# A change to a kernel

A Trainium2 kernel in raw Bass. Each change is traced through the code before it is run; then its result is given, and at the end why.

## The inputs

From the reference program:

~~~python
D_MODEL = 1024
BATCH = 1
SEQ = 512
DEPTH = 2
DEC_BATCH = 8
DEC_SEQ = 8
PAST_LEN = 256
PAGE_SIZE = 128
HEAD_DIM = 64
N_MOBA_HEADS = 4
N_SWA_HEADS = 4
SWA_GROUPS = ((128, 1), (512, 4), (2048, 16))
N_SWA_GROUPS = len(SWA_GROUPS)
N_ATTN_HEADS = N_MOBA_HEADS + N_SWA_GROUPS * N_SWA_HEADS
ATTN_IN = 3 * N_ATTN_HEADS * HEAD_DIM
ATTN_OUT = (N_MOBA_HEADS + N_SWA_HEADS) * HEAD_DIM
MOBA_BLOCK = 256
MOBA_TOPK = 3
Q_BLOCK = 128
ROPE_THETA = 10000.0
GLA_HEADS = 4
GLA_DK = D_MODEL // 2 // GLA_HEADS
GLA_DV = D_MODEL // GLA_HEADS
GLA_RANK = 16
GLA_TAU = 16.0
GLA_CHUNK = 64
GLA_IN = 2 * GLA_HEADS * GLA_DK + 2 * GLA_HEADS * GLA_DV
D_FF = 2816
CONV_W = 3
N_EVEN = (DEPTH + 1) // 2
N_ODD = DEPTH // 2
DN_ALPHA = (2.0 * DEPTH) ** 0.25
DN_BETA = (8.0 * DEPTH) ** -0.25
LN_EPS = 1e-5
RMS_EPS = 1e-6
kernel_name = "moba_dilated_gla_convffn_deepnorm_step"
~~~

The reference program's inputs, by name, type and shape:

~~~text
x_prompt: float32 [1, 512, 1024]
x_sample: float32 [8, 8, 1024]
cache_moba_kv: float32 [1, 20, 128, 2, 4, 64]
state_swa0_kv: float32 [1, 8, 128, 2, 4, 64]
state_swa1_kv: float32 [1, 8, 256, 2, 4, 64]
state_swa2_kv: float32 [1, 8, 256, 2, 4, 64]
state_gla: float32 [1, 8, 4, 128, 256]
state_ffn_conv: float32 [2, 8, 2, 5632]
page_table: int32 [8, 2]
attn_w_in: float32 [1, 1024, 3072]
attn_w_out: float32 [1, 512, 1024]
gla_w_in: float32 [1, 1024, 3072]
gla_w_a1: float32 [1, 1024, 16]
gla_w_a2: float32 [1, 16, 512]
gla_b_a: float32 [1, 512]
gla_norm_g: float32 [1, 256]
gla_w_out: float32 [1, 1024, 1024]
ln_mix_g: float32 [2, 1024]
ln_mix_b: float32 [2, 1024]
ffn_w_up: float32 [2, 1024, 5632]
ffn_conv_w: float32 [2, 3, 5632]
ffn_conv_b: float32 [2, 5632]
ffn_w_down: float32 [2, 2816, 1024]
ln_ffn_g: float32 [2, 1024]
ln_ffn_b: float32 [2, 1024]
~~~

## The kernel

This version passes the check below. Parts that the changes do not touch are left out, as marked.

~~~python
from contextlib import ExitStack
import concourse.bass as bass
from concourse import mybir
F32 = mybir.dt.float32
F32R = mybir.dt.float32r
I32 = mybir.dt.int32
U8 = mybir.dt.uint8
ALU = mybir.AluOpType
ACT = mybir.ActivationFunctionType
AXX = mybir.AxisListType.X
P = 128
D = 1024
KD = D // P
NP = 512
SEQS, T_NEW = 8, 8
NS = SEQS * T_NEW
NT = NP + NS
TILES = [(0, P), (P, P), (2 * P, P), (3 * P, P), (NP, NS)]
NTILE = len(TILES)
PQ = NP // P
HALF = 512
SPLIT = NT // 2
PRE = NP - SPLIT
HD = 64
# ... lines 25 to 28 left out
SIDE = 2 * SEQS + 4
UP_RUNS = [(1, 0), (0, 0), (1, 1), (0, 1)]
TAIL = 2 + 2 * SEQS
# ... lines 32 to 35 left out
GH, GK, GV = 4, 128, 256
NLEV = 7
# ... lines 38 to 43 left out
NBLK = 7
# ... lines 45 to 49 left out
UNIT = 2048
UNITS = ([("attn_in", c, NTILE) for c in range(12)] + [("attn_out", c, NTILE) for c in range(2)]
# ... lines 52 to 55 left out
UNIT_NO = {(k, c): n for n, (k, c, _) in enumerate(UNITS)}
STEPS_BEFORE = [sum(s for _, _, s in UNITS[:n]) for n in range(len(UNITS) + 1)]
# ... lines 58 to 86 left out
def decayed_of(m):
    h, l = divmod(m, NLEV + 1)
    return None if l == NLEV else h * NLEV + l
LEVEL_STEPS = GH * (NLEV + 1)
# ... lines 91 to 99 left out
class Count:
    def __init__(self, sem):
        self.sem, self.n = sem, 0
    def one(self):
        self.n += 1
        return 1
def build_program(nc, io):
    with ExitStack() as ctx:
        def sb(name, shape, dt=F32):
            return ctx.enter_context(nc.sbuf_tensor(name, shape, dt))
        def sem(name):
            return ctx.enter_context(nc.semaphore(name))
        SBUF_FIRST = 16512
        def at_place(name, shape, first, dt=F32):
            return nc.alloc_sbuf_tensor_at(name, shape, dt, offset=SBUF_FIRST + 4 * first)
# ... lines 115 to 120 left out
        w_lo = at_place("w_lo", [P, 2, UNIT], 23552, F32R)
        ident = at_place("ident", [P, P], 27648)
        ln_stats = at_place("ln_stats", [P, NTILE, 2, 6], 27776)
        ln_mv = at_place("ln_mv", [P, NTILE, 2], 27840)
        ln_sd = at_place("ln_sd", [P, NTILE, 2], 27856)
        eps_ln = at_place("eps_ln", [P, 2], 27872)
        page_ids = at_place("page_ids", [1, 16], 27880, I32)
        arena = at_place("arena", [P, 24592], 27904)
# ... lines 129 to 135 stand in the diff
        xTh = xh_reg[:, :].rearrange("p (k n) -> p k n", k=KD)
        xTl = xl_reg[:, :].rearrange("p (k n) -> p k n", k=KD)
        def cut(region, at, n):
            return region[:, at:at + n]
# ... lines 140 to 152 stand in the diff
        small = cut(arena, 19712, 216)
        mx = small[:, 0:64].rearrange("p (n g) -> p n g", g=4)
# ... lines 155 to 184 left out
        g_v = cut(arena, 0, 5120).rearrange("p (t c) -> p t c", t=NTILE)
        g_r = cut(arena, 5120, 5120).rearrange("p (t c) -> p t c", t=NTILE)
        g_q = cut(arena, 10240, GH * NT).rearrange("p (h n) -> p h n", h=GH)
# ... lines 188 to 191 left out
        att = [cut(arena, at, NT) for at in (18304, 18880, 20064, 20640)]
        from_start = [lev_e[:, i] for i in range(2)]
# ... lines 194 to 200 left out
        g_rs = g_small[:, 20:40].rearrange("p (t h) -> p t h", t=NTILE)
        g_ba = g_small[:, 40:44]
        g_norm = cut(arena, 19776, GV)
# ... lines 204 to 209 left out
        g_qb = pair_of(0, NT)
# ... lines 211 to 213 left out
        g_qz = [x[:, 0:SEQS * NS].rearrange("p (s n) -> p s n", s=SEQS) for x in qz_places]
        g_qz_own = [x.rearrange("p (s n) -> p s n", s=SEQS)[:, :, 0:T_NEW] for x in qz_places]
        g_kz = [x.rearrange("p (s n) -> p s n", s=SEQS) for x in pair_of(4736, SEQS * P)]
        g_state = pair_of(6784, GV)
        g_sst = [x.rearrange("p (s n) -> p s n", s=SEQS)
                 for x in (cut(gla_side, 7296, SEQS * GV), cut(arena, 21560, SEQS * GV))]
        squares = cut(gla_side, 9344, GV)
        gb_of = [gb, gb, cut(arena, 10240, 2 * D).rearrange("p (a c) -> p a c", a=2), gb]
        x_loaded = [sem(f"x_loaded{t}") for t in range(NTILE)]
# ... lines 223 to 232 left out
        steps = sem("steps")
        turned = sem("turned")
        turned_out = sem("turned_out")
        vec = sem("vec")
# ... lines 237 to 253 left out
        sc_done = sem("sc_done")
        so_scaled = sem("so_scaled")
# ... lines 256 to 262 stand in the diff
        ln_root = sem("ln_root")
        ln_done = sem("ln_done")
# ... lines 265 to 276 left out
        s_state_out = [sem(f"s_state_out{i}") for i in range(2)]
        decays = sem("decays")
# ... lines 279 to 281 left out
        gates = sem("gates")
# ... lines 283 to 285 left out
        lev_zero = sem("lev_zero")
        lev_diff = sem("lev_diff")
        lev_exp = sem("lev_exp")
        lev_ready = sem("lev_ready")
# ... lines 290 to 292 left out
        go_done = sem("go_done")
        gs_done = sem("gs_done")
        sq_done = sem("sq_done")
        go_read = sem("go_read")
        gs_read = sem("gs_read")
        y_ready = sem("y_ready")
# ... lines 299 to 306 left out
        BATCH_BEFORE_SAMPLE = UP0 + 4 * sum(P_BATCH) + PQ
# ... lines 308 to 312 left out
        BATCH_O = [UP0 + 4 * sum(P_BATCH[:qi + 1]) + qi for qi in range(PQ)]
        LO_BATCHES = ([b for b in range(TURNS_X)] + BATCH_O
# ... lines 315 to 320 stand in the diff
        block = ctx.enter_context(nc.Block())
        def unit_source(n):
            kind, c, _ = UNITS[n]
            if kind in ("attn_in", "gla_vr", "gla_out"):
                w = {"attn_in": io["attn_w_in"], "gla_vr": io["gla_w_in"], "gla_out": io["gla_w_out"]}[kind][0]
# ... lines 326 to 335 left out
            src = w[k0 * P:(k0 + kn) * P, c0:c0 + cn].rearrange("(k p) c -> p k c", p=P)
            dst = raw[:, n % 2, 0:unit_width(n)].rearrange("p (k c) -> p k c", k=kn)[:, :, 0:cn]
            return [(dst[:, a:a + kn // 2, :], src[:, a:a + kn // 2, :]) for a in (0, kn // 2)]
# ... lines 339 to 341 left out
        def _(sp):
            def load_unit(n):
                if n >= 2:
# ... lines 345 to 354 stand in the diff
            sp.dma_start(page_ids[:, :], io["page_table"].rearrange("s (g o) -> o (s g)", o=1)).then_inc(pages_loaded, 16)
            for n in range(2, 14):
                load_unit(n)
            sp.wait_ge(turned, TURNS_X)
            sp.dma_start(s_mask, io["sample_masks"][:, 0, :]).then_inc(smask_loaded, 16)
            sp.wait_ge(pages_loaded, 16)
            def cache_rows(s, what):
                def to(b, n):
                    return k_stage[s % 2][:, b:b + n, :] if what == 0 else values_of[s][:, b:b + n, :]
                done = k_cached[s % 2] if what == 0 else v_cached[s // 4]
                if what == 0 and s >= 2:
                    sp.wait_ge(turned, keys_turned(s - 2))
                for pg in range(2):
                    page = sp.value_load(page_ids[0:1, 2 * s + pg:2 * s + pg + 1], min_val=0,
                                         max_val=io["cache_moba_kv"].shape[1] - 1)
                    src = io["cache_moba_kv"][0, bass.ds(page, 1), :, what].rearrange("o r h d -> r o (h d)")
                    sp.dma_start(to(pg, 1), src).then_inc(done, 16)
                for g in range(3):
                    src = io[f"state_swa{g}_kv"][0, s, :, what].rearrange("(b r) h d -> r b (h d)", r=P)
                    sp.dma_start(to(CACHE_BLOCK[g + 1], GROUP_PAST[g + 1] // P), src).then_inc(done, 16)
            for s in range(2):
                cache_rows(s, 0)
            sp.wait_ge(steps, STEPS_BEFORE[12])
            for s in range(4):
                cache_rows(s, 1)
            for g in range(3):
                rows = io[f"state_swa{g}_kv"].shape[2]
                sp.dma_start(io[f"swa{g}_s"][0, :, 0:rows - T_NEW].rearrange("s r a h d -> s (r a h d)"),
                             io[f"state_swa{g}_kv"][0, :, T_NEW:rows].rearrange("s r a h d -> s (r a h d)")).then_inc(kv_stored, 16)
            for s in range(2, SEQS):
                cache_rows(s, 0)
                if s in (4, 5):
                    sp.wait_ge(turned, BATCH_O[PQ - 1] + 1)
                    cache_rows(s, 1)
            sp.wait_ge(s_read, 16 * 4 + 4)
            sp.dma_start(s_mask, io["sample_masks"][:, 1, :]).then_inc(smask_loaded, 16)
# ... lines 391 to 399 stand in the diff
                                 .rearrange("q o c -> q (o c)")).then_inc(gb_loaded, 16)
            def ffn_up(l):
                for a, (r0, rn, src) in enumerate((
                        (0, 2 * SEQS, io["state_ffn_conv"][l].rearrange("s r c -> (s r) c")),
                        (2 * SEQS, 3, io["ffn_conv_w"][l]),
                        (2 * SEQS + 3, 1, io["ffn_conv_b"][l:l + 1, :]))):
                    sp.dma_start(side[r0:r0 + rn, :], src).then_inc(side_loaded, 16)
                base = UNIT_NO[(f"up{l}", 0)]
                with sp.Fori(0, NJ // 2) as i:
                    for u in range(2):
                        sp.wait_ge(lo_done, i * 2 + (base + u - 1))
                        slot = (base + u) % 2
                        place = raw[:, slot, :].rearrange("p (v k c) -> p v k c", v=2, k=KD)
                        for v in range(2):
                            src = (io["ffn_w_up"][l].rearrange("(k p) c -> p k c", p=P)
                                   [:, :, bass.ds((i * 2 + u) * P + v * DFF, P)])
                            sp.dma_start(place[:, v, :, :], src).then_inc(raw_loaded[slot], 16)
# ... lines 417 to 458 left out
        def _(pe):
# ... lines 460 to 569 left out
            def sample_values(tile):
# ... lines 571 to 579 left out
                for merged in range(2):
# ... lines 581 to 583 left out
                    for i in mine:
# ... lines 585 to 589 left out
                        for s4 in range(4):
                            rows = slice(32 * s4, 32 * s4 + 32)
                            mm = pe.matmul(ps[rows, 4, cols], pT[:, i, rows], values_of[4 * tile + s4][:, cb, :], start=False,
# ... lines 593 to 597 left out
                for j in range(4):
                    mm = pe.transpose(ps[:, 7, j * P:(j + 1) * P], o_tok[:, j * P:(j + 1) * P], ident[:, :])
                mm.then_inc(so_turned, 1)
            turn_keys(0)
            pe.wait_ge(qz_ready, 1)
            for s in range(SEQS):
# ... lines 604 to 606 left out
                pe.wait_ge(turned_out, keys_turned(s))
                if s4 == 0:
                    pe.wait_ge(s_read, 64 + 4 * tile)
                for g in range(4):
                    rows = slice(32 * s4, 32 * s4 + 32)
                    past = GROUP_PAST[g]
                    for pair in range(2):
                        b = pair * NBLK + CACHE_BLOCK[g]
                        pe.matmul(ps[rows, g, 0:past], qz[:, 2 * g + pair, s].rearrange("p h q -> p (h q)"),
                                  kcT[s % 2][:, b:b + past // P, :].rearrange("p b c -> p (b c)"),
                                  start=pair == 0, stop=pair == 1, tile_position=(0, 32 * s4))
                    for pair in range(2):
                        mm = pe.matmul(ps[rows, g, past:past + NS], qz[:, 2 * g + pair, s].rearrange("p h q -> p (h q)"),
                                       qkT[:, 8 + 2 * g + pair, NP:NT],
                                       start=pair == 0, stop=pair == 1, tile_position=(0, 32 * s4))
# ... lines 622 to 628 stand in the diff
                for v in range(2):
                    turn([(j * SIDE, side[0:SIDE, (v * NJ + j) * P:(v * NJ + j + 1) * P]) for j in range(NJ)])
            def products_before_norm(stage, groups, before_tile=None):
                sums = norm_sums(stage)
                for c, t in norm_steps(stage):
                    n = NORM_UNITS[stage][c]
                    half, g = divmod(c, len(groups(0)))
                    k0, kn = groups(c)[g]
                    unit_here(n)
                    if stage % 2 == 0 and (c, t) == norm_steps(stage)[-5]:
                        turn_sides(stage // 2)
                    if before_tile is not None:
                        before_tile(c, t)
# ... lines 642 to 648 stand in the diff
                    turn_x(t)
            def run_here(m, stage, first_batch):
# ... lines 651 to 659 left out
            def ffn(l):
# ... lines 661 to 673 left out
                def turn_tail(j, u, first):
# ... lines 675 to 677 left out
                    for v in range(2):
                        mm = pe.transpose(ps[0:TAIL, TURN[u], v * P:v * P + P], tl[:, u, v, :], ident[:, :])
# ... lines 680 to 734 left out
            def level_products(m):
# ... lines 736 to 742 left out
                for c in range(PQ):
                    mm = pe.matmul(ps[:, TURN[m % 2], c * P:(c + 1) * P], kk[:, c * P:(c + 1) * P], qq[:, c * P:(c + 1) * P],
                                   start=True, stop=True)
                mm.then_inc(lev_prod, 1)
                if LEV_WITH_SAMPLE[l]:
                    if m:
                        pe.wait_ge(lev_read, levels_done(m - 1))
                    pe.matmul(ps[0:NS, 7, 0:NS], kk[:, NP:NT], qq[:, NP:NT], start=True, stop=True).then_inc(lev_prod, 1)
            for i in range(8):
# ... lines 752 to 754 left out
                for t in range(NTILE):
# ... lines 756 to 759 left out
                    if 0 <= m < LEVEL_STEPS:
# ... lines 761 to 763 left out
            def turn_keys_of(h):
                pe.wait_ge(kz_ready, 3 * h + 1)
                turn([(c * P, g_kb[h % 2][:, c * P:(c + 1) * P]) for c in range(PQ)])
# ... lines 767 to 775 stand in the diff
                pe.wait_ge(turned_out, BATCH_GLA + 2 * h + 2)
                for c in range(PQ):
# ... lines 778 to 802 stand in the diff
                        turn_keys_of(h + 1)
                    state_product(h, PQ + s, g_kz[par][0:NS, s, :], vv)
            def turn_y(t):
                r0, n = TILES[t]
                pe.wait_ge(y_ready, t + 1)
                for half in range(2):
                    turn([(j * P, g_r[0:n, t, (half * 4 + j) * P:(half * 4 + j + 1) * P]) for j in range(4)])
# ... lines 810 to 821 left out
        def _(act):
            batch = Count(turned_out)
            def take(dst, src_view, wait_more=None):
                act.wait_ge(turned, batch.n + 1)
# ... lines 826 to 831 left out
            def split_hi(n):
                act.wait_ge(raw_loaded[n % 2], 16 * LOADS * (n // 2 + 1))
                if n >= 2:
                    act.wait_ge(steps, freed(n - 2))
                a = unit_width(n)
                act.activation(w_hi[:, n % 2, 0:a], raw[:, n % 2, 0:a], ACT.Copy).then_inc(hi_done, 1)
# ... lines 838 to 886 left out
            def sample_probs(tile):
# ... lines 888 to 892 left out
                if tile:
                    act.wait_ge(spv_done, tile)
                for b0 in range(0, len(KEY_BLOCKS), 4):
                    blocks = KEY_BLOCKS[b0:b0 + 4]
                    full = [b[1] for b in blocks]
                    act.wait_ge(turned, batch.n + 1)
                    bank = TURN[batch.n % 2]
                    for j, kn in enumerate(full):
                        ins = act.activation(pT[0:kn, b0 + j, :], ps[0:kn, bank, j * P:(j + 1) * P], ACT.Copy)
                    ins.then_inc(turned_out, batch.one())
            take_keys(0)
            for s in range(SEQS):
                if s + 1 < SEQS:
# ... lines 906 to 913 stand in the diff
                    n = TILES[t][1]
                    act.wait_ge(ln_var, stage * NTILE + t + 1)
# ... lines 916 to 918 left out
                    if t == 3 and stage < 3:
                        split_hi(NORM_UNITS[stage][-1] + 1)
# ... lines 921 to 928 left out
            def ffn(l):
# ... lines 930 to 932 left out
                def copy_up(j, u, first):
                    slot = (base + u + 1) % 2
                    act.wait_ge(raw_loaded[slot], (j - u) * 16 + 32 * ((base + u + 1) // 2 + 1))
                    act.wait_ge(steps, j * 4 + STEPS_BEFORE[base])
# ... lines 937 to 1013 left out
            for run in range(2):
                ins = act.activation(g_t1[0:16, run * SPLIT:(run + 1) * SPLIT], ps[0:16, (4, 7)[run], 0:SPLIT], ACT.Copy)
            ins.then_inc(fm_read, 1)
# ... lines 1017 to 1021 left out
            act.activation(g_tmp, zz, ACT.Abs).then_inc(gates, 1)
            act.wait_ge(gates, 1)
            act.activation(g_tmp, g_tmp, ACT.Exp, scale=-1.0).then_inc(gates, 1)
            act.wait_ge(gates, 2)
            act.activation(g_tmp, g_tmp, ACT.Ln, bias=1.0).then_inc(gates, 1)
            def decay(m):
                g = decayed_of(m) if m < LEVEL_STEPS else None
                if g is not None:
                    act.wait_ge(lev_diff, g + 1)
                    e = lev_e[:, g % 2, 0:NT if g % NLEV < 3 else NP]
                    act.activation(e, e, ACT.Exp, scale=1.0 / TAU).then_inc(lev_exp, 1)
            for i in range(8):
                c, late = divmod(i, 2)
                for t in range(NTILE):
# ... lines 1036 to 1043 stand in the diff
                    act.wait_ge(steps, steps_at("gla_vr", i, t))
                    dst = (g_v if c < 2 else g_r)[0:n, t, (c % 2) * HALF:(c % 2 + 1) * HALF]
                    act.activation(dst, ps[0:n, t, :], ACT.Copy).then_inc(tok_read, 1)
            split_hi(UNIT_NO[("gla_out", 1)])
            sq = Count(sq_done)
            def decays_of(h):
                if h == 0:
                    act.wait_ge(lev_ready, GH * NLEV)
                elif h >= 2:
                    act.wait_ge(gs_read, (h - 1) * HEAD_STEPS)
                act.activation(from_start[h % 2], g_b[:, h], ACT.Exp, scale=1.0 / TAU).then_inc(decays, 1)
                act.wait_ge(end_diff, h + 1)
                act.activation(to_end, to_end, ACT.Exp, scale=1.0 / TAU).then_inc(decays, 1)
            def take_keys_of(h):
                if h >= 2:
                    act.wait_ge(gs_done, (h - 1) * HEAD_STEPS)
# ... lines 1060 to 1064 left out
            for t in range(NTILE):
                n = TILES[t][1]
                act.activation(g_r[0:n, t, :], g_r[0:n, t, :], ACT.Silu).then_inc(r_gate, 1)
            for h in range(GH):
                for t in range(NTILE):
                    if t == 3 and h + 1 < GH:
                        decays_of(h + 1)
                    n = TILES[t][1]
# ... lines 1073 to 1079 stand in the diff
            act.wait_ge(sq_done, GH * NTILE)
            act.activation(g_rs.rearrange("p t h -> p (t h)"), g_ss.rearrange("p t h -> p (t h)"), ACT.Sqrt,
# ... lines 1082 to 1088 stand in the diff
                split_hi(UNIT_NO[("gla_out", c)] + 1)
            ln_roots(2)
# ... lines 1091 to 1093 left out
        def _(dve):
            vs = Count(vec)
            def settle():
                dve.wait_ge(vec, vs.n)
            dve.memset(eps_ln[:, 0:1], LN_EPS)
            dve.memset(eps_ln[:, 1:2], RMS_EPS).then_inc(vec, vs.one())
            def split_lo(n):
                dve.wait_ge(hi_done, n + 1)
                a = unit_width(n)
                dve.tensor_tensor(w_lo[:, n % 2, 0:a], raw[:, n % 2, 0:a], w_hi[:, n % 2, 0:a].bitcast(F32),
                                  ALU.subtract).then_inc(lo_done, 1)
# ... lines 1105 to 1184 left out
            for tile in range(2):
# ... lines 1186 to 1201 left out
                dve.reciprocal(srd[:, tile, :], sden[:, tile, :]).then_inc(vec, vs.one())
                settle()
                dve.wait_ge(spv_done, tile + 1)
                if tile == 0:
                    dve.wait_ge(turned, BATCH_O[PQ - 1] + 1)
                for merged in range(2):
                    cols = slice(256 * merged, 256 * merged + 256)
                    dve.tensor_scalar(o_tok[:, cols], ps[:, 4, cols], srd[:, tile, merged:merged + 1], None,
                                      ALU.mult).then_inc(so_scaled, 1)
                dve.wait_ge(so_turned, tile + 1)
                for part in range(2):
                    for merged in range(2):
                        for pair in range(2):
                            for b in range(2):
                                src = (ps[HD * b:HD * b + HD, 7, (2 * merged + pair) * P:(2 * merged + pair + 1) * P]
                                       .rearrange("p (s h q) -> p s h q", s=4, h=4)[:, :, 2 * pair + b, :])
                                t0 = NP + 32 * tile
                                hi, lo = [x[HD * b:HD * b + HD, 2 * merged + pair, t0:t0 + 32].rearrange("p (s q) -> p s q", s=4)
                                          for x in (xTh, xTl)]
                                ins = (dve.tensor_tensor(lo, src, hi.bitcast(F32), ALU.subtract) if part
                                       else dve.tensor_copy(hi, src))
                    if part == 0:
# ... lines 1224 to 1233 stand in the diff
                dve.bn_stats(ln_stats[0:n, t, half, :], z).then_inc(vec, vs.one())
            def normalise(stage, t):
                n = TILES[t][1]
                settle()
                dve.bn_aggr(ln_mv[0:n, t, :], ln_stats[0:n, t, :, :]).then_inc(ln_var, 1)
                dve.wait_ge(ln_var, stage * NTILE + t + 1)
                x = x_tok[0:n, t, :]
                dve.scalar_tensor_tensor(x, x, ln_mv[0:n, t, 0:1], gb_of[stage][0:n, 0, :], ALU.subtract, ALU.mult).then_inc(vec, vs.one())
                dve.wait_ge(ln_root, stage * NTILE + t + 1)
                dve.reciprocal(ln_sd[0:n, t, 1:2], ln_sd[0:n, t, 0:1]).then_inc(vec, vs.one())
                settle()
                dve.scalar_tensor_tensor(x, x, ln_sd[0:n, t, 1:2], gb_of[stage][0:n, 1, :], ALU.mult, ALU.add).then_inc(ln_done, 1)
            def residual_ln(stage, duty, first_batch):
# ... lines 1247 to 1250 left out
                for i, (c, t) in enumerate(norm_steps(stage)):
                    if t == 0 and c < len(units) - 1:
                        duty(c)
                    half, late = divmod(c, per_half)
# ... lines 1255 to 1283 left out
            def conv(j, u, l, first, amid=None):
# ... lines 1285 to 1289 left out
                for v in (1, 0):
# ... lines 1291 to 1294 left out
                    for tap in range(3):
# ... lines 1296 to 1300 left out
                        for y, e in ((yp, ep), (ys, es)):
                            if tap == 0:
                                ins = dve.tensor_scalar(y, e, w, fj[:, u, v, SIDE - 1:SIDE], ALU.mult, ALU.add)
                            else:
                                ins = dve.scalar_tensor_tensor(y, e, w, y, ALU.mult, ALU.add)
                            ins.then_inc(conv_step, 1)
                if not first:
                    dve.wait_ge(tail_turned, j + (l * NJ - 1))
                for v in range(2):
                    dve.tensor_copy(tl[:, u, v, 0:2], ext[:, u, v, 512:514])
                    ins = dve.tensor_copy(tl[:, u, v, 2:TAIL].rearrange("p (s r) -> p s r", r=2), ext_s[:, u, v, :, 8:10])
                ins.then_inc(tail_ready, 1)
                dve.wait_ge(conv_step, base + 12)
                dve.wait_ge(silu_done, j + (l * NJ + 1))
                dve.tensor_tensor(hT[:, bass.ds(j, 1), :].rearrange("p o n -> p (o n)"), conv_y[:, u, 0, :],
                                  conv_y[:, u, 1, :], ALU.mult).then_inc(conv_step, 1)
            def ffn(l):
                conv(0, 0, l, True)
                conv(1, 1, l, True)
                with dve.Fori(1, NJ // 2 - 1) as i:
                    conv(i * 2, 0, l, False)
# ... lines 1322 to 1328 stand in the diff
            down_norm(0, BATCH_LN1)
            for n in units_of("gla_qk", 4) + [UNIT_NO[("gla_a1", 0)]]:
                split_lo(n + 1)
            dve.memset(g_ss, 0.0).then_inc(vec, vs.one())
            dve.wait_ge(gla_loaded, 96)
            dve.tensor_copy(g_mask, mask_words).then_inc(vec, vs.one())
            dve.wait_ge(gates, 3)
# ... lines 1336 to 1339 left out
            for h in range(GH):
                ins = dve.tensor_tensor_scan(g_b[:, h], g_reset, g_b[:, h], 0.0, ALU.mult, ALU.add)
            ins.then_inc(scanned, 1)
# ... lines 1343 to 1346 left out
            def differences(m):
                g = decayed_of(m) if m < LEVEL_STEPS else None
                if g is None:
                    return
                h, l = divmod(g, NLEV)
                half = 1 << l
                ncol = NT if l < 3 else NP
                if g >= 2:
                    dve.wait_ge(lev_ready, g - 1)
                b, d = blocks(g_b[:, h], ncol, half), blocks(lev_e[:, g % 2], ncol, half)
                ref = b[:, :, 0, half - 1:half].to_broadcast([P, ncol // (2 * half), half])
                dve.tensor_tensor(d[:, :, 1, :], b[:, :, 1, :], ref, ALU.subtract)
                dve.tensor_tensor(d[:, :, 0, :], ref, b[:, :, 0, :], ALU.subtract).then_inc(lev_diff, 1)
            def decayed(m):
                g = decayed_of(m)
                if g is None:
                    return
                h, l = divmod(g, NLEV)
                half = 1 << l
                ncol = NT if l < 3 else NP
                dve.wait_ge(lev_exp, g + 1)
                if g == 0:
                    dve.wait_ge(lev_zero, 2)
                if g >= 2:
                    before = [n for n in range(m) if decayed_of(n) == g - 2][0]
                    dve.wait_ge(lev_prod, levels_done(before))
                e = blocks(lev_e[:, g % 2], ncol, half)
                q, k = blocks(g_q[:, h], ncol, half), blocks(g_k[:, h], ncol, half)
                dve.tensor_tensor(blocks(lev_q[:, g % 2], ncol, half)[:, :, 1, :], q[:, :, 1, :], e[:, :, 1, :], ALU.mult)
                dve.tensor_tensor(blocks(lev_k[:, g % 2], ncol, half)[:, :, 0, :], k[:, :, 0, :], e[:, :, 0, :],
                                  ALU.mult).then_inc(lev_ready, 1)
            def placed(m):
# ... lines 1379 to 1383 left out
                else:
                    dve.wait_ge(lev_zero, 6)
                a = att[h]
                mask = g_mask[:, l:l + 1, :].to_broadcast([P, PQ, P])
                dve.copy_predicated(a[:, 0:NP].rearrange("p (c n) -> p c n", c=PQ), mask,
                                    ps[:, TURN[m % 2], :].rearrange("p (c n) -> p c n", c=PQ)).then_inc(lev_read, 1)
                if LEV_WITH_SAMPLE[l]:
                    dve.wait_ge(lev_prod, n + 2)
# ... lines 1392 to 1397 stand in the diff
                        split_lo(UNIT_NO[("gla_vr", i)] + 1)
# ... lines 1399 to 1411 stand in the diff
                par = h % 2
                if h:
                    dve.wait_ge(kz_ready, 3 * h - 2)
                for a, b, n, c in ((0, NP, PQ, P), (NP, NT, SEQS, T_NEW)):
                    bb = g_b[:, h, a:b].rearrange("p (n c) -> p n c", n=n)
# ... lines 1417 to 1430 stand in the diff
                if h >= 2:
                    dve.wait_ge(gs_done, (h - 1) * HEAD_STEPS)
                dve.wait_ge(turned_out, BATCH_GLA + 2 * h + 2)
                dve.tensor_tensor(g_kz[par][0:NS, :, :], g_kt[par][0:NS, PQ:PQ + 1, :].to_broadcast([NS, SEQS, P]),
                                  seq_of_row.rearrange("p (s o) -> p s o", o=1).to_broadcast([NS, SEQS, P]), ALU.mult).then_inc(kz_ready, 1)
            def gate_out(h, t):
                n = h * NTILE + t
                rows = TILES[t][1]
                dve.wait_ge(sq_done, n + 1)
# ... lines 1440 to 1450 stand in the diff
                if c >= 2:
                    dve.wait_ge(go_done, h * NTILE + c)
                if c == 1 and h:
                    dve.wait_ge(p_state_out, 16 * h)
# ... lines 1455 to 1464 stand in the diff
                for c in range(PQ):
                    bring_state(h, c)
# ... lines 1467 to 1469 left out
                    prepare(h + 1)
                gate_out(h, 3)
# ... lines 1472 to 1502 stand in the diff
        def _(pool):
            pool.dma_start(ident[:, :], io["ident"]).then_inc(consts_loaded, 16)
            def zero_pads():
                for x in (xTh, xTl):
                    pool.memset(x[:, :, NT:SLOT].bitcast(F32), 0.0).then_inc(pad_zero, 1)
# ... lines 1508 to 1535 left out
            for c in range(8):
                for b in range(2):
                    src = qkT[HD * b:HD * b + HD, c, NP:NT].rearrange("p (s q) -> p s q", s=SEQS)
                    ins = pool.tensor_copy(qz[HD * b:HD * b + HD, c, :, 2 * (c % 2) + b, :], src)
            ins.then_inc(qz_ready, 1)
# ... lines 1541 to 1550 left out
            pool.wait_ge(soT_ready, 2)
            pool.wait_ge(steps, STEPS_BEFORE[14])
# ... lines 1553 to 1555 left out
            for z in (lev_q, lev_k):
                pool.memset(z, 0.0).then_inc(lev_zero, 1)
# ... lines 1558 to 1563 stand in the diff
                pool.wait_ge(gs_read, (h + 1) * HEAD_STEPS)
# ... lines 1565 to 1572 stand in the diff
                n = TILES[t][1]
                pool.wait_ge(ln_done, 3 * NTILE + t + 1)
                dst = (io["y_prompt"][0, t * P:(t + 1) * P, :] if t < PQ
                       else io["y_sample"].rearrange("s t c -> (s t) c"))
                pool.dma_start(dst, x_tok[0:n, t, :]).then_inc(y_stored, 16)
# ... lines 1578 to 1580 left out
            for i in range(2):
                pool.wait_ge(s_state_out[i], 32)
# ... lines 1583 to 1597 left out
def shape_constants():
    import numpy as np
    past_len, theta, off = 256, 10000.0, -1.0e30
    half = HD // 2
# ... lines 1602 to 1639 left out
def kernel(**inputs):
# ... lines 1641 to 1644 left out
    arrays, io = {}, {}
    given = {name: np.ascontiguousarray(inputs[name]) for name in _INS}
    for name, a in list(given.items()) + list(shape_constants().items()):
        arrays[f"in_{name}"] = a
        io[name] = nc.dram_tensor(f"in_{name}", a.shape, mybir.dt.from_np(a.dtype), kind="ExternalInput").ap()
    for name, shape in _OUTS:
        io[name] = nc.dram_tensor(f"out_{name}", shape, F32, kind="ExternalOutput").ap()
# ... lines 1652 to 1654 left out
~~~

## The check

Each version is built for the chip and then run in the instruction-level simulator with its race detector on. The run must end, and the outputs must be finite and agree with the reference within bounds. A version can fail by a data race, a semaphore race, a deadlock, NaN or inf, wrong values, a read of memory that it has not written, or a refusal by the build. The simulator fills memory that was never written with NaN and refuses most reads of bytes that still belong to an earlier tile. The race detector takes semaphore waits and drains, with what follows from them, as order. Queue order serves between TensorE's matmuls and transposes, except in the row-tile case below; on another engine it does not order a compute instruction's write after an earlier compute instruction's read, whatever the distance. It also counts as data races, when nothing orders them, two engines on one PSUM bank and 32-partition quadrant, reads included; two matmuls from different row tiles of one tiling mode into one bank and quadrant; and two Pool instructions in which different Q7 cores both read or both write the same 16 partitions, the cores being counted from each operand's start partition. A wait on an engine's compute instruction covers its earlier compute instructions. Most reads of SBUF or PSUM bytes last written under another tensor's name are refused, padding included.

## Change 1, to the kernel above

~~~diff
--- before.py
+++ after.py
@@ -129,7 +129,7 @@
         attn_side = at_place("attn_side", [P, 4 * SLOT], 5120 + 4 * SLOT)
         attn_side2 = at_place("attn_side2", [P, 4 * SLOT], 10240 + 4 * SLOT)
         gla_side = at_place("gla_side", [P, 2 * KD * SLOT], 5120)
-        v_cache_reg = at_place("v_cache_reg", [P, 4 * NBLK * 256], 19456)
+        v_cache_reg = at_place("v_cache_reg", [P, 4, UNIT], 19456)
         ps = ctx.enter_context(nc.psum_tensor("ps", [P, 8, HALF], F32))
         TURN = (5, 6)
         x_tok = x_reg[:, :].rearrange("p (t c) -> p t c", t=NTILE)
@@ -140,13 +140,13 @@
         gb = cut(arena, 21560, 2 * D).rearrange("p (a c) -> p a c", a=2)
         v_tok = cut(arena, 0, 5120).rearrange("p (t c) -> p t c", t=NTILE)
         qkT = cut(arena, 5120, 16 * NT).rearrange("p (c n) -> p c n", c=16)
-        v_cache = v_cache_reg[:, :].rearrange("p (s b c) -> p s b c", s=4, b=NBLK)
         masks = cut(arena, 14336, 1792)
         MASK_AT = [0, 512, 768, 1280]
         s_buf = cut(arena, 16128, 3584).rearrange("p (b c) -> p b c", b=2)
-        values_of = [v_cache[:, s % 4] for s in range(SEQS)]
-        for s_, region_ in ((4, masks), (5, cut(arena, 16128 + 1792, 1792))):
-            values_of[s_] = region_.rearrange("p (b c) -> p b c", b=NBLK)
+        values_of = [region.rearrange("p (b c) -> p b c", b=NBLK) for region in
+                     [v_cache_reg[:, i, 0:NBLK * 256] for i in range(4)]
+                     + [masks, cut(arena, 16128 + 1792, 1792)]
+                     + [v_cache_reg[:, i, 0:NBLK * 256] for i in (1, 3)]]
         def score_at(qi, g):
             width = (qi + 1) * P
             return [0, 512, 512 + min(width, 256), 512 + min(width, 256) + width][g]
@@ -256,7 +256,7 @@
         spv_done = sem("spv_done")
         so_turned = sem("so_turned")
         soT_ready = sem("soT_ready")
-        x_again = sem("x_again")
+        x_again = [sem(f"x_again{t}") for t in range(NTILE)]
         gb_loaded = sem("gb_loaded")
         z_read = sem("z_read")
         ln_var = sem("ln_var")
@@ -315,6 +315,10 @@
                       + [b0 + b for b0 in (BATCH_LN0, BATCH_LN1, BATCH_Y, BATCH_LN2) for b in range(TURNS_X)])
         def keys_turned(s):
             return BATCH_BEFORE_SAMPLE + (s + 1) * K_BATCH + (SP_BATCH if s > 5 else 0)
+        def state_place(n):
+            return ps[:, n % 4, n // 4 % 2 * GV:n // 4 % 2 * GV + GV]
+        def head_out_place(n, rows):
+            return ps[0:rows, (4, 7)[n % 2], n // 2 % 2 * GV:n // 2 % 2 * GV + GV]
         def h_count(l, c, t):
             before = l * (2 * len(DOWN_GROUPS) + NTILE - 1)
             return before + (t + 1 if c == 0 else c + NTILE)
@@ -345,10 +349,12 @@
                     sp.wait_ge(lo_done, n - 1)
                 for dst, src in unit_source(n):
                     sp.dma_start(dst, src).then_inc(raw_loaded[n % 2], 16)
-            for t in range(NTILE):
+            def load_x(t, done):
                 n = TILES[t][1]
                 src = io["x_prompt"][0, t * P:(t + 1) * P, :] if t < PQ else io["x_sample"].rearrange("s t c -> (s t) c")
-                sp.dma_start(x_tok[0:n, t, :], src).then_inc(x_loaded[t], 16)
+                sp.dma_start(x_tok[0:n, t, :], src).then_inc(done[t], 16)
+            for t in range(NTILE):
+                load_x(t, x_loaded)
                 if t == 1:
                     load_unit(0)
             load_unit(1)
@@ -391,9 +397,11 @@
             sp.wait_ge(spv_done, 1)
             for s in range(6, SEQS):
                 cache_rows(s, 1)
+            sp.wait_ge(turned, keys_turned(6))
+            load_x(0, x_again)
             sp.wait_ge(spv_done, 2)
-            sp.dma_start(x_tok[:, 0:PQ, :], io["x_prompt"][0].rearrange("(t p) c -> p t c", p=P)).then_inc(x_again, 16)
-            sp.dma_start(x_tok[0:NS, PQ, :], io["x_sample"].rearrange("s t c -> (s t) c")).then_inc(x_again, 16)
+            for t in range(1, NTILE):
+                load_x(t, x_again)
             def load_ln(n, which, l):
                 for a, v in enumerate((io[f"ln_{which}_g"], io[f"ln_{which}_b"])):
                     sp.dma_start(gb_of[n][:, a, :], v[l:l + 1, :].partition_broadcast(P)
@@ -622,7 +630,6 @@
                 mm.then_inc(sc_done, 1)
                 if s in (4, 7):
                     sample_values(s // 7)
-            pe.wait_ge(soT_ready, 2)
             lo_here(BATCH_O[PQ - 1], 1)
             def turn_sides(l):
                 pe.wait_ge(side_loaded, 48 * (l + 1))
@@ -642,7 +649,10 @@
                     if half == 1 and g == 0:
                         pe.wait_ge(z_read, 2 * stage * NTILE + sums.index((0, t)) + 1)
                     project(n, t, k0, kn, g == 0, g == len(groups(0)) - 1)
-            products_before_norm(0, lambda c: [(0, 4)])
+            def samples_here(c, t):
+                if t == PQ:
+                    pe.wait_ge(soT_ready, 2)
+            products_before_norm(0, lambda c: [(0, 4)], samples_here)
             def after_ln(stage, tiles):
                 for t in tiles:
                     pe.wait_ge(ln_done, stage * NTILE + t + 1)
@@ -767,9 +777,9 @@
                 turn([(0, g_kb[h % 2][:, NP:NT])])
             def state_product(h, i, lhs, rhs):
                 n = h * HEAD_STEPS + i
-                if n >= 4:
-                    pe.wait_ge(gs_read, n - 3)
-                pe.matmul(ps[:, n % 4, 0:GV], lhs, rhs, start=True, stop=True).then_inc(gs_done, 1)
+                if n >= 8:
+                    pe.wait_ge(gs_read, n - 7)
+                pe.matmul(state_place(n), lhs, rhs, start=True, stop=True).then_inc(gs_done, 1)
             turn_keys_of(0)
             for h in range(GH):
                 par = h % 2
@@ -778,25 +788,25 @@
                     state_product(h, c, g_kt[par][:, c, :], g_v[:, c, h * GV:(h + 1) * GV])
                 for c in range(PQ):
                     n = h * NTILE + c
-                    if n >= 2:
-                        pe.wait_ge(go_read, n - 1)
-                    bank = (4, 7)[n % 2]
-                    mm = pe.matmul(ps[:, bank, 0:GV], att[h][:, c * P:(c + 1) * P], g_v[:, c, h * GV:(h + 1) * GV],
+                    if n >= 4:
+                        pe.wait_ge(go_read, n - 3)
+                    place = head_out_place(n, P)
+                    mm = pe.matmul(place, att[h][:, c * P:(c + 1) * P], g_v[:, c, h * GV:(h + 1) * GV],
                                    start=True, stop=c == 0)
                     if c >= 1:
                         pe.wait_ge(gs_read, h * HEAD_STEPS + c)
-                        mm = pe.matmul(ps[:, bank, 0:GV], g_qb[par][:, c * P:(c + 1) * P], g_state[(c - 1) % 2],
+                        mm = pe.matmul(place, g_qb[par][:, c * P:(c + 1) * P], g_state[(c - 1) % 2],
                                        start=False, stop=True)
                     mm.then_inc(go_done, 1)
                 n = h * NTILE + PQ
-                pe.wait_ge(go_read, n - 1)
-                bank = (4, 7)[n % 2]
+                pe.wait_ge(go_read, n - 3)
+                place = head_out_place(n, NS)
                 vv = g_v[0:NS, PQ, h * GV:(h + 1) * GV]
                 pe.wait_ge(kz_ready, 3 * h + 3)
                 pe.wait_ge(gla_state_in[par], 16 * (h // 2 + 1))
-                pe.matmul(ps[0:NS, bank, 0:GV], att[h][0:NS, NP:NT], vv, start=True, stop=False)
+                pe.matmul(place, att[h][0:NS, NP:NT], vv, start=True, stop=False)
                 for s in range(SEQS):
-                    mm = pe.matmul(ps[0:NS, bank, 0:GV], g_qz[par][:, s, :], g_sst[par][:, s, :], start=False, stop=s == SEQS - 1)
+                    mm = pe.matmul(place, g_qz[par][:, s, :], g_sst[par][:, s, :], start=False, stop=s == SEQS - 1)
                 mm.then_inc(go_done, 1)
                 for s in range(SEQS):
                     if s == 4 and h + 1 < GH:
@@ -906,8 +916,10 @@
                     take_keys(s + 1)
                 if s in (4, 7):
                     sample_probs(s // 7)
+                if s == 5:
+                    act.wait_ge(spv_done, 1)
+                    split_hi(12)
             act.wait_ge(spv_done, 2)
-            split_hi(12)
             split_hi(13)
             def ln_roots(stage):
                 for t in range(NTILE):
@@ -1036,8 +1048,8 @@
                     if t == 0:
                         split_hi(UNIT_NO[("gla_vr", i)] + 1)
                     m = i * NTILE + t - LEV_FIRST
-                    if m + 1 >= 0:
-                        decay(m + 1)
+                    if m + 2 >= 0:
+                        decay(m + 2)
                     if not late:
                         continue
                     n = TILES[t][1]
@@ -1073,7 +1085,7 @@
                     act.wait_ge(go_done, sq.n + 1)
                     if sq.n >= 1:
                         act.wait_ge(sq_done, sq.n)
-                    act.activation(squares[0:n, :], ps[0:n, (4, 7)[sq.n % 2], 0:GV], ACT.Square,
+                    act.activation(squares[0:n, :], head_out_place(sq.n, n), ACT.Square,
                                    accum_out=g_ss[0:n, t, h:h + 1]).then_inc(sq_done, sq.one())
                 if h + 1 < GH:
                     take_keys_of(h + 1)
@@ -1082,7 +1094,6 @@
                            bias=eps_ln[:, 1:2], scale=1.0 / GV).then_inc(gates, 1)
             act.wait_ge(p_state_out, 16 * GH)
             act.wait_ge(s_state_out[0], 32)
-            act.wait_ge(s_state_out[1], 32)
             for t in range(NTILE):
                 take_x(t)
             for c in range(1, 3):
@@ -1224,10 +1235,13 @@
                         ins.then_inc(vec, vs.one())
                         settle()
                 ins.then_inc(soT_ready, 1)
-            split_lo(12)
+                if tile == 0:
+                    split_lo(12)
             def residual(stage, half, t, step, count):
                 n = TILES[t][1]
                 dve.wait_ge(steps, step)
+                if count <= 2 * NTILE and half == 0:
+                    dve.wait_ge(x_again[t], 16)
                 z = x_tok[0:n, t, half * HALF:(half + 1) * HALF]
                 dve.scalar_tensor_tensor(z, z, ALPHA, ps[0:n, t, :], ALU.mult, ALU.add).then_inc(z_read, 1)
                 dve.wait_ge(z_read, count)
@@ -1322,7 +1336,6 @@
                     conv(i * 2 + 1, 1, l, False)
                 conv(NJ - 2, 0, l, False)
                 conv(NJ - 1, 1, l, False, lambda: h_split(l, 0))
-            dve.wait_ge(x_again, 32)
             residual_ln(0, lambda c: split_lo(13), BATCH_LN0)
             dve.wait_ge(v_stored, V_STORES)
             ffn(0)
@@ -1392,6 +1405,9 @@
                     dve.copy_predicated(a[0:NS, NP:NT], g_mask[0:NS, l, 0:NS], ps[0:NS, 7, 0:NS]).then_inc(lev_read, 1)
             differences(0)
             differences(1)
+            decayed(0)
+            dve.wait_ge(lev_ready, 1)
+            differences(2)
             for i in range(1, 8):
                 for t in range(NTILE):
                     if t == 0:
@@ -1399,13 +1415,11 @@
                     m = i * NTILE + t - LEV_FIRST
                     if not 0 <= m < LEVEL_STEPS:
                         continue
-                    decayed(m)
                     if m >= 1:
                         placed(m - 1)
-                    g = decayed_of(m)
-                    if g is not None:
-                        dve.wait_ge(lev_ready, g + 1)
-                    differences(m + 2)
+                    if m + 1 < LEVEL_STEPS:
+                        decayed(m + 1)
+                    differences(m + 3)
             placed(LEVEL_STEPS - 1)
             split_lo(UNIT_NO[("gla_out", 1)])
             def prepare(h):
@@ -1417,14 +1431,17 @@
                     ins = dve.tensor_tensor(to_end[:, a:b].rearrange("p (n c) -> p n c", n=n),
                                             bb[:, :, c - 1:c].to_broadcast([P, n, c]), bb, ALU.subtract)
                 ins.then_inc(end_diff, 1)
-                dve.wait_ge(decays, 2 * h + 1)
                 if h >= 2:
                     dve.wait_ge(go_done, (h - 1) * NTILE)
                     dve.wait_ge(turned, BATCH_GLA + 2 * (h - 1))
-                dve.tensor_tensor(g_qb[par], g_q[:, h], from_start[par], ALU.mult).then_inc(vec, vs.one())
+                if h == 0:
+                    dve.wait_ge(steps, STEPS_BEFORE[UNIT_NO[("gla_out", 0)]])
                 dve.wait_ge(decays, 2 * h + 2)
                 dve.tensor_tensor(g_kb[par], g_k[:, h], to_end, ALU.mult).then_inc(kz_ready, 1)
+                dve.tensor_tensor(g_qb[par], g_q[:, h], from_start[par], ALU.mult).then_inc(vec, vs.one())
                 settle()
+                if h == 0:
+                    dve.wait_ge(lev_zero, 8)
                 dve.tensor_copy(g_qz_own[par], g_qb[par][:, NP:NT].rearrange("p (s t) -> p s t", s=SEQS)).then_inc(kz_ready, 1)
             def prepare_samples(h):
                 par = h % 2
@@ -1440,11 +1457,11 @@
                 if h == 0:
                     dve.wait_ge(r_gate, t + 1)
                 r = g_r[0:rows, t, h * GV:(h + 1) * GV]
-                dve.tensor_tensor(r, ps[0:rows, (4, 7)[n % 2], 0:GV], r, ALU.mult).then_inc(go_read, 1)
+                dve.tensor_tensor(r, head_out_place(n, rows), r, ALU.mult).then_inc(go_read, 1)
             def bring_state(h, c):
                 n = h * HEAD_STEPS + c
                 dve.wait_ge(gs_done, n + 1)
-                bank = ps[:, n % 4, 0:GV]
+                bank = state_place(n)
                 if c == 0:
                     dve.tensor_copy(g_state[0], bank).then_inc(gs_read, 1)
                     return
@@ -1455,10 +1472,12 @@
                 dve.wait_ge(gs_read, n)
                 dve.scalar_tensor_tensor(g_state[c % 2], g_state[(c - 1) % 2], from_start[h % 2][:, c * P + P - 1:c * P + P], bank,
                                          ALU.mult, ALU.add).then_inc(gs_read, 1)
-            dve.wait_ge(steps, STEPS_BEFORE[UNIT_NO[("gla_out", 0)]])
-            for z in g_qz:
-                dve.memset(z, 0.0).then_inc(vec, vs.one())
-            settle()
+            def normed(t):
+                n = TILES[t][1]
+                for h in range(GH):
+                    r = g_r[0:n, t, h * GV:(h + 1) * GV]
+                    ins = dve.scalar_tensor_tensor(r, r, g_rs[0:n, t, h:h + 1], g_norm[0:n, :], ALU.mult, ALU.mult)
+                ins.then_inc(y_ready, 1)
             prepare(0)
             prepare_samples(0)
             for h in range(GH):
@@ -1472,31 +1491,30 @@
                 gate_out(h, 4)
                 for s in range(SEQS):
                     n = h * HEAD_STEPS + PQ + s
+                    if h == GH - 1 and s == 4:
+                        dve.wait_ge(gates, 4)
+                        dve.reciprocal(g_rs, g_rs).then_inc(vec, vs.one())
+                        settle()
+                        dve.wait_ge(go_read, GH * NTILE)
+                        normed(0)
+                        normed(1)
                     if s == 0:
                         dve.wait_ge(go_done, (h + 1) * NTILE)
                     dve.wait_ge(gs_done, n + 1)
                     col = NP + s * T_NEW + T_NEW - 1
                     state = g_sst[h % 2][:, s, :]
-                    dve.scalar_tensor_tensor(state, state, from_start[h % 2][:, col:col + 1], ps[:, n % 4, 0:GV],
+                    dve.scalar_tensor_tensor(state, state, from_start[h % 2][:, col:col + 1], state_place(n),
                                              ALU.mult, ALU.add).then_inc(gs_read, 1)
                 if h + 1 < GH:
                     prepare_samples(h + 1)
-            dve.wait_ge(gates, 4)
-            dve.reciprocal(g_rs, g_rs).then_inc(vec, vs.one())
-            settle()
-            dve.wait_ge(go_read, GH * NTILE)
-            for t in range(NTILE):
-                n = TILES[t][1]
-                for h in range(GH):
-                    r = g_r[0:n, t, h * GV:(h + 1) * GV]
-                    ins = dve.scalar_tensor_tensor(r, r, g_rs[0:n, t, h:h + 1], g_norm[0:n, :], ALU.mult, ALU.mult)
-                ins.then_inc(y_ready, 1)
+            for t in range(2, NTILE):
+                normed(t)
             dve.wait_ge(p_state_out, 16 * GH)
             dve.wait_ge(s_state_out[0], 32)
-            dve.wait_ge(s_state_out[1], 32)
             for t in range(NTILE):
                 x_los(BATCH_Y, t)
             residual_ln(2, lambda c: split_lo(UNIT_NO[("gla_out", c)] + 1) if c else None, BATCH_LN2)
+            dve.wait_ge(s_state_out[1], 32)
             ffn(1)
             down_norm(1, None)
         @block.gpsimd
@@ -1558,6 +1576,9 @@
             pool.wait_ge(scanned, 2)
             for z in att:
                 pool.memset(z, 0.0).then_inc(lev_zero, 1)
+            pool.wait_ge(steps, STEPS_BEFORE[UNIT_NO[("gla_out", 0)]])
+            for z in g_qz:
+                pool.memset(z, 0.0).then_inc(lev_zero, 1)
             for h in range(GH):
                 pool.wait_ge(gs_read, h * HEAD_STEPS + PQ)
                 pool.dma_start(io["gla_p"][0, 0, h], g_state[1]).then_inc(p_state_out, 16)
@@ -1565,8 +1586,7 @@
                 pool.dma_start(io["gla_s"][0, :, h].rearrange("s d v -> d s v"), g_sst[h % 2]).then_inc(s_state_out[h % 2], 16)
             pool.wait_ge(go_read, GH * NTILE)
             pool.wait_ge(p_state_out, 16 * GH)
-            for i in range(2):
-                pool.wait_ge(s_state_out[i], 32)
+            pool.wait_ge(s_state_out[0], 32)
             zero_pads()
             ffn(1)
             for t in range(NTILE):
~~~

### Trace

1. Hunks in order.
- a. `v_cache_reg` becomes [P,4,UNIT] at 19456; `values_of[0..3]` are rows 0..3, `values_of[6,7]` rows 1 and 3.
- b. `x_again` becomes five semaphores; `load_x(0, x_again)` moves ahead of `spv_done` 2, behind `turned >= keys_turned(6)`.
- c. `state_place(n)`: bank n%4, column half n//4%2. `head_out_place(n)`: bank (4,7)[n%2], column half n//2%2.
- d. PE wait on `soT_ready` 2 moves into `samples_here` at t == PQ.
- e. `state_product` waits `gs_read >= n-7` instead of n-3; head outputs wait `go_read >= n-3` instead of n-1.
- f. ACT `split_hi(12)` moves to s == 5 behind `spv_done` 1; DVE `split_lo(12)` moves to the end of tile 0.
- g. `decay(m+2)`; DVE `decayed(m+1)`, `differences(m+3)`, the `lev_ready` wait removed.
- h. ACT Square, `gate_out`, `bring_state` and the sample states read the new places.
- i. `s_state_out[1]` waits dropped on ACT and Pool, moved later on DVE.
- j. `prepare` reordered; the `g_qz` memset moves to Pool (`lev_zero` 7, 8); `normed(0,1)` moves into the last head.

2. Space (a). 19456 + 4·2048 = 27648, exactly where `ident` starts, so nothing overlaps it. `w_lo` at 23552 is rows 2 and 3 of `v_cache_reg` (19456 + 4096 = 23552). The place of `w_hi` is left out. Rows 1 and 3 for sequences 6 and 7 keep slot 0 of `w_lo` (row 2) free. The loads of 6 and 7 follow `sp.wait_ge(spv_done, 1)`, which covers the PE's reads of sequences 1 and 3. No build refusal here.

3. Early split of unit 12 (f). 12 % 2 = 0, so `w_lo[:,0]` is row 2, which holds `values_of[2]`, read in tile 0. ACT waits `spv_done` 1 before `split_hi(12)`; `split_lo(12)` waits `hi_done` 13 and DVE has waited `spv_done` 1 itself. Tile 1 reads `values_of[4..7]` = masks, arena, rows 1 and 3. Ordered. A cycle? PE runs `sample_values(0)` at s == 4 and ACT runs `sample_probs(0)` at s == 4, before the new wait at s == 5, so `spv_done` 1 does not depend on anything behind it in the printed lines.

4. State products in PSUM (c, e, h). Each head has PQ + SEQS = 12 products: indices run `h * HEAD_STEPS + PQ + s` with s up to 7. GV = 256 fp32 is half of a 512-column bank. For h = 0:
- n = 0..3: banks 0..3, columns 0:256, no wait.
- n = 4..7: banks 0..3, columns 256:512, no `gs_read` wait, since `if n >= 8`.
- n = 8: bank 0, columns 0:256, `pe.wait_ge(gs_read, 1)`.
- n = 9, 10, 11: banks 1, 2, 3, waits 2, 3, 4.
Before the change n waited `gs_read >= n-3`, meaning read n-4, the previous user of the same bank, was finished. Now it waits only for read n-8. Is read n-4, on the other half of the same bank, ordered with write n? The Trainium skill, "PSUM — Partial Sum Buffer", states that two engines on one bank and quadrant collide even at disjoint columns, and the check counts this as a race.
- n = 4..6: the PE passed `pe.wait_ge(gs_read, h * HEAD_STEPS + c)` for c = 1..3, so reads 0..2 are done. Closed.
- n = 7 writes bank 3; read 3 is `bring_state(0,3)`, which raises `gs_read` to 4. The PE has seen `gs_read` 3 and `go_read` 1 (n = 4, n-3). Lines 1467 to 1469 are left out, so the place of `gate_out(h,0)` against `bring_state(h,3)` is not settled. Left open.
- n = 8 writes `ps[:,0,0:256]` on all 128 partitions. Read 4 is the DVE `scalar_tensor_tensor(state, state, ..., state_place(4))` on bank 0, columns 256:512, behind `go_done >= 5` and `gs_done >= 5`. The PE's waits before n = 8 are `gs_read` 1, `kz_ready` 3, and in `turn_keys_of(1)` `kz_ready >= 4`. That last value comes from `prepare(1)`, which DVE issues before `gate_out(h,3)` and before the sample loop, so it does not cover read 4. Read 4 waits `gs_done` 5 only, not 9. Neither side orders the other: a bank conflict on bank 0.
- The same holds for 9/5, 10/6, 11/7 and for the last head (n = 44 against read 40).

5. Head outputs (c, e, h). n = 0: bank 4, columns 0:256; n = 1: bank 7, 0:256; n = 2: bank 4, 256:512; n = 3: bank 7, 256:512; n = 4: bank 4, 0:256. The first matmul of n = 2 has no `go_read` wait now (`if n >= 4`); before, it waited `go_read` 1. ACT's Square of n = 0 reads bank 4 after `go_done` 1 and the Silu run. The PE's knowledge at that point is `gs_read >= 1` from c = 1, raised by `bring_state(0,0)`, the first DVE step of the head, which waits only on `gs_done` 1. That covers neither the Square nor `gate_out(0,0)`. In the other direction, the Square waits only `go_done` 1, not 3. The PE write of n = 2 and the ACT read of n = 0 share bank 4 on all four quadrants with no order between them. This conflict comes ahead of step 4's in PE order. Values would survive the `start=True` clears, since each group completes before the next on that bank opens; the conflict is the fault.

6. Level pipeline (g). `differences(m+3)` writes `lev_e[g%2]` and contains `dve.wait_ge(lev_ready, g - 1)`, which needs `decayed` of g-2. With no skipped level that is m+1, issued just before it, so the wait is met and the overwrite follows the read. Across a skipped step (l == NLEV) g-2 is older still. The prologue gives `decayed(0)`, `lev_ready` 1, `differences(2)`. `decayed(m+1)` waits `lev_prod` for step m-1 or earlier, after `placed(m-1)`; PE's step m-1 needs `lev_read` of earlier steps, already issued. ACT's `decay(m+2)` guard depends on LEV_FIRST, which is left out; whether `decay(0)` is still issued cannot be settled.

7. `x_tok` reload (b, d). `residual` waits `x_again[t]` 16 for the first stage, half 0. Which side buffers alias tile 0 of `x_reg` is left out, as is the `UP_RUNS`-style order of `norm_steps`. In the first stage's products the PE reads the sample columns of xTh only at t == PQ, behind `soT_ready` 2.

8. `prepare` and Pool memset (j). `decays >= 2h+2` covers `from_start` (2h+1). The memsets of `g_qz` raise `lev_zero` from 6 to 8, and DVE waits 8 before the first `g_qz_own` copy. `normed(0)` waits `gates` 4, which ACT raises after `sq_done` 20, independent of the remaining sample states. No cycle there.

9. Dropped `s_state_out[1]` waits (i). `g_sst[1]` is arena 21560..23608, outside `gla_side`, so `take_x` and `zero_pads` do not touch it. DVE waits again before `ffn(1)`; other arena writers in ACT's `ffn` are left out.

10. Weighing. The bank conflicts of steps 5 and 4 follow from printed lines and hold on every schedule, because no wait orders them. The open points in steps 6 and 7 come earlier but are only possible. The forecast is a data race on PSUM, first at bank 4 between the PE write of head output 2 and the ACT read of head output 0, with bank 0 (n = 8 against read 4) behind it.

Verdict before the run: it fails with a data race (chance of passing: 4 in 100).

### Result

The version failed with a data race.

~~~text
PsumBankConflict: PSUM bank conflict (core 0): Activation READ(ps) and the earlier PE WRITE(ps) both use PSUM bank 4, partitions 0-31, and nothing orders them: the earlier instruction is PE instruction #5688 and engine Activation is only synchronized with PE instructions through #5684.
Prior Instruction I-5554 :  PE Matmult wait:S[gs_read]>=2 out=[dt.float32@ps_set+2304:[[4096, 128], [1, 256]]] in=[dt.float32@gla_side_64_set+7040:[[10240, 128], [1, 256]], dt.float32@gla_side_64_set+256:[[10240, 128], [1, 128]]] start_tensor_calc=False stop_tensor_calc=True tile_size=(128, 128) tile_position=(0, 0)  update:S[go_done]++1
Current Instruction I-8411 : ACT Activation wait:S[go_done]>=1 out=[dt.float32@gla_side_64_set+9344:[[10240, 128], [1, 256]], dt.float32@arena_61_set+19712:[[24592, 128], [1, 1]]] in=[dt.float32@ps_set+2048:[[4096, 128], [1, 256]], 0, 1, 0] func=ActivationFunctionType.Square  update:S[sq_done]++1
~~~

## Trying a fix

Step 5 found this: bank 4, Square at `sq_done` 0 reading from 2048 against output 2 at 2304. I-5554 is its second matmul. Step 4 names the same slip in `gs_read`. Neither half may be written with nothing ordering it against its bank's previous reader, so the old wait distances are restored.

~~~diff
--- before.py
+++ after.py
@@ -778,6 +778,6 @@
             def state_product(h, i, lhs, rhs):
                 n = h * HEAD_STEPS + i
-                if n >= 8:
-                    pe.wait_ge(gs_read, n - 7)
+                if n >= 4:
+                    pe.wait_ge(gs_read, n - 3)
                 pe.matmul(state_place(n), lhs, rhs, start=True, stop=True).then_inc(gs_done, 1)
             turn_keys_of(0)
@@ -789,6 +789,6 @@
                 for c in range(PQ):
                     n = h * NTILE + c
-                    if n >= 4:
-                        pe.wait_ge(go_read, n - 3)
+                    if n >= 2:
+                        pe.wait_ge(go_read, n - 1)
                     place = head_out_place(n, P)
                     mm = pe.matmul(place, att[h][:, c * P:(c + 1) * P], g_v[:, c, h * GV:(h + 1) * GV],
@@ -800,5 +800,5 @@
                     mm.then_inc(go_done, 1)
                 n = h * NTILE + PQ
-                pe.wait_ge(go_read, n - 3)
+                pe.wait_ge(go_read, n - 1)
                 place = head_out_place(n, NS)
                 vv = g_v[0:NS, PQ, h * GV:(h + 1) * GV]
~~~

`go_read` n-1 covers `gate_out` of output n-2, which itself waits for its Square; `gs_read` n-3 covers state read n-4. Both banks' readers are then ordered before the next write. These distances stood before the change, and `gates` 4 needs no later sample product, so no cycle appears. The hidden risk is the dropped `s_state_out[1]` waits: `gb` and `g_sst[1]` share arena 21560, and a left-out load or an early writer in `ffn(1)` may have relied on them. Chance of passing: 70 in 100.

The patched version passed the check.

The pass bears out, in the simulator only, that the restored waits order each write behind its bank's earlier readers, in both rings. The patch cures the fault. It gives up the deeper rings of hunk e; no write may now start before the last read of the other half of its bank, so the halves in `state_place` and `head_out_place` serve no purpose. The rest of the change stays. The state-product wait was not tested alone, and the forecast's `s_state_out[1]` doubt was a guess at left-out lines.

## Why change 1 failed

The rule is in the Trainium skill, "PSUM — Partial Sum Buffer": two engines on one bank and quadrant must be ordered, even at disjoint columns. Before the change, `pe.wait_ge(go_read, n - 1)` held each head output behind its bank's last `gate_out`, which itself waits for the Square.

By that skill page, a chip raises `PSUM_COLLISION` (status 1004) and colliding reads mostly return wrong data when the accesses overlap in time; not run on a chip.

The trace in hindsight. Step 5 decided it. It argued from the first matmul of output 2; the message names the second, into the same place. Step 9's claim that `take_x` and `zero_pads` miss `g_sst[1]` rested on the left-out places of `xh_reg` and `xl_reg`, and step 4's list of waits before n = 8 passed over the left-out body of `turn`. That list also omits printed waits that the PE has passed by then (`gs_read` 3, `go_read` 1, `turned_out` and `gla_state_in`); none of them covers read 4, so the step's conclusion does not change. The doubts of steps 6, 7 and 9 (`decay(0)`, the `x_tok` reload, the dropped `s_state_out[1]` waits) are settled for the simulator: the patched version keeps those lines and passes. The failing run did not reach the bank 0 conflict. In the patched version write 8 waits `gs_read` 5, which covers read 4, and write 7 waits `gs_read` 4, which closes the n = 7 doubt wherever `gate_out(h,0)` stands.

To carry over. When a change packs two PSUM results into the column halves of one bank and relaxes the wait to match the deeper ring, check that waits still order each matmul, in one direction or the other, against every other engine's access to the same bank and 32-partition quadrant, not only against the accesses to its own columns.
